# A change to a kernel

A Trainium2 kernel in raw Bass. Each change is traced through the code before it is run; then its result is given, and at the end why.

## The inputs

From the reference program:

~~~python
D_MODEL = 1024
BATCH = 1
SEQ = 256
DEPTH = 1
N_Q_HEADS = 16
N_KV_HEADS = 2
HEAD_DIM = 64
Q_PER_KV = N_Q_HEADS // N_KV_HEADS
WINDOW = 128
BLOCK = 128
ROPE_THETA = 500000.0
ROPE_DIM = HEAD_DIM // 4
ATTN_W = N_Q_HEADS * HEAD_DIM
KV_W = N_KV_HEADS * HEAD_DIM
CONV_CH = D_MODEL
CONV_WIDTH = 31
D_FF = 2816
PLE_DIM = 256
EPS = 1e-6
NEG_INF = -1e30
SPLIT_SIZES = (ATTN_W, KV_W, KV_W, 2 * CONV_CH, 2 * D_MODEL)
D_IN = sum(SPLIT_SIZES)
N_MOD = 9
GLA_HEADS = 4
GLA_DK = D_MODEL // 2
GLA_DV = D_MODEL
GLA_HK = GLA_DK // GLA_HEADS
GLA_HV = GLA_DV // GLA_HEADS
GLA_RANK = 16
GLA_TAU = 16.0
GLA_CHUNK = 64
FOX_HEADS = 16
FOX_HD = D_MODEL // FOX_HEADS
FOX_W = FOX_HEADS * FOX_HD
Q_BLOCK = 128
SPLITS = (GLA_DK, GLA_DK, GLA_DV, GLA_RANK, GLA_DV, FOX_W, FOX_W, FOX_W, FOX_HEADS, D_MODEL, D_MODEL)
IN_COLS = 2 * GLA_DK + 2 * GLA_DV + GLA_RANK + 3 * FOX_W + FOX_HEADS + 2 * D_MODEL
_drawn_inputs = setup_inputs
def setup_inputs(seed=0):
    out = dict(first_inputs(seed))
    for name, value in second_inputs(seed + 1).items():
        if name != "x":
            out[name + "_2"] = value
    return out
def setup_inputs(seed=0):
    import zlib
    import numpy as np
    out = dict(_drawn_inputs(seed))
    spreads = {}
    factors = {'mix_norm': 2.753,
     'q_norm': 8.0,
     'k_norm': 8.0,
     'sinks': 32.934,
     'dw_b': 4.133,
     'conv_ln_g': 3.019,
     'conv_ln_b': 8.0,
     'ffn2_norm': 3.12,
     'ple_gate_norm': 42.515,
     'g_post_2': 12.546,
     'b_a_2': 6.257,
     'b_f_2': 64.0,
     'g_gla_2': 29.6,
     'ple_norm': 6.191,
     'w_pb_2': 4.959}
    for name, (base, spread) in spreads.items():
        noise = np.random.default_rng([zlib.crc32(name.encode()), seed]).standard_normal(out[name].shape)
        drawn = base * np.exp(spread * noise) if base else spread * noise
        out[name] = __import__('jax').numpy.asarray(drawn.astype(out[name].dtype))
    for name, factor in factors.items():
        out[name] = (out[name] * factor).astype(out[name].dtype)
    return out
~~~

## The kernel

This version passes the check below. Parts that the changes do not touch are left out, as marked.

~~~python
from contextlib import ExitStack
import concourse.bass as bass
from concourse import mybir
F32 = mybir.dt.float32
F32R = mybir.dt.float32r
BF16 = mybir.dt.bfloat16
I32 = mybir.dt.int32
ALU = mybir.AluOpType
ACT = mybir.ActivationFunctionType
AX = mybir.AxisListType.X
P = 128
S = 256
T = S // P
D = 1024
KC = D // P
FF = 2816
FC = FF // P
HALF = 256
# ... lines 19 to 24 left out
TAPS = 31
# ... lines 26 to 31 left out
AUG = HD + 2
ROWS = ([("dw_w", i) for i in range(TAPS)] + [("dw_b", 0), ("conv_ln_g", 0), ("conv_ln_b", 0),
# ... lines 34 to 38 left out
NROW = len(ROWS)
C_ID, C_ONES, C_TRI, C_D, C_W, C_COS, C_SIN, C_GLA = 0, 128, 256, 384, 512, 640, 656, 672
# ... lines 41 to 62 left out
def two_blocks(nc, A, consts, out):
    ctx = ExitStack()
    with ctx:
        at = [nc.sbuf_base + 31 & ~31]
        def place(name, shape, dt=F32, base=None):
            size = 1
            for n in shape[1:]:
                size *= n
            size *= 2 if dt == BF16 else 4
            if base is None:
                base = at[0]
                at[0] += size + 31 & ~31
            return nc.alloc_sbuf_tensor_at(name, shape, dt, offset=base), base, base + (size + 31 & ~31)
        def keep(name, shape, dt=F32):
            return place(name, shape, dt)[0]
        raw = keep("raw", [P, RAW, UNIT])
        w_hi = keep("w_hi", [P, SPLIT, UNIT], F32R)
        w_lo = keep("w_lo", [P, SPLIT, UNIT], F32R)
        x = keep("x", [P, T, D])
        a_hi = keep("a_hi", [P, KC, S], F32R)
# ... lines 83 to 90 stand in the diff
        par = keep("par", [P, KC, NROW])
        csil = keep("csil", [P, KC])
        gain0 = keep("gain0", [P, KC])
        modA = keep("modA", [P, 3, KC])
        modB = keep("modB", [P, 3, KC])
        gq = keep("gq", [P, HD])
# ... lines 97 to 106 left out
        rs36 = keep("rs36", [P, 36])
        st = keep("st", [P, 4, 6, 4])
        nsink = keep("nsink", [P, NH])
        kd, KD0, _ = place("kd", [P, GH * S])
        b_lo_f, _, _ = place("b_lo_f", [P, 2 * S], F32, KD0)
        prod, _, _ = place("prod", [P, 4, S], F32, KD0)
# ... lines 113 to 120 stand in the diff
        h, _, _ = place("h", [P, T, D], F32, HB)
# ... lines 122 to 128 stand in the diff
        y, _, e = place("y", [P, KC, S], F32, e)
        qkv, Q0, e = place("qkv", [P, T, 1280], F32, e)
        gates, _, e = place("gates", [P, T, 2 * D], F32, e)
        assert e <= END, (e, END)
        qT, _, _ = place("qT", [P, KC, S], F32, ARENA)
        cf, _, _ = place("cf", [P, KC, S], F32, ARENA)
        ysq, _, e = place("ysq", [P, KC, S], F32, Q0)
        lnb, _, e = place("lnb", [P, 2, S], F32, e)
        lnt, _, _ = place("lnt", [P, 3, S], F32, B0)
        qsq, _, e = place("qsq", [P, T, 18, HD], F32, B0)
        rope, _, e = place("rope", [P, T, 4, 18, 8], F32, e)
        assert e <= GT0
        pr, _, e = place("pr", [P, 2, 512], F32, B0)
        pt, _, e = place("pt", [P, 2, 512], F32, e)
        kTz, _, e = place("kTz", [P, 2, 2, S], F32, e)
        kdup, _, e = place("kdup", [P, T, 2, 2, HD], F32, e)
        assert e <= GT0
        emb, _, e = place("emb", [P, T, D], F32, ARENA)
        grow, _, _ = place("grow", [P, D], F32, B0 + 4096)
        pin, _, _ = place("pin", [P, T, 256], F32, B0 + 12288)
        va, _, e = place("va", [P, T, D], F32, ARENA2)
        ra, _, e = place("ra", [P, T, D], F32, e)
        gates2, _, _ = place("gates2", [P, T, 2 * D], F32, ARENA2)
        qa, QA0, e = place("qa", [P, GH, S], F32, e)
        ka, _, e = place("ka", [P, GH, S], F32, e)
        ggla, _, e = place("ggla", [P, D], F32, e)
        bc, _, e = place("bc", [P, GH, S], F32, e)
        AT, _, e = place("AT", [P, 3, GH, P], F32, e)
        qb, _, e = place("qb", [AUG, NH, S], F32, e)
        kb, _, e = place("kb", [AUG, NH, S], F32, e)
        vb, _, e = place("vb", [P, T, D], F32, e)
        ga_ss, _, e = place("ga_ss", [P, 5, 8], F32, e)
        assert e <= nc.sbuf_usable_end
        glam, _, _ = place("glam", [P, NGLA, P], F32, GT0)
        zt, _, _ = place("zt", [P, T, 512], F32, B0)
        aug, _, e = place("aug", [P, T, 8, AUG], F32, B0)
        AUGB = e - B0
        ya, _, e = place("ya", [P, GH, S], F32, e)
        la, _, e = place("la", [P, GH, S], F32, e)
        assert e <= GT0
        dd, _, e = place("dd", [P, 2, 512], F32, B0 + AUGB)
        gtmp, _, e = place("gtmp", [P, 512], F32, e)
        qd, _, e = place("qd", [P, GH * S], F32, e)
        sm, _, e = place("sm", [P, T, 32], F32, e)
        lf, _, e = place("lf", [P, 3, T, NH], F32, e)
        Fc, _, e = place("Fc", [P, T, NH], F32, e)
        alT, _, e = place("alT", [16, S], F32, e)
        assert e <= GT0
        pr2, _, e = place("pr2", [P, 2, 512], F32, QA0)
        pt2, _, e = place("pt2", [P, 2, 512], F32, e)
        ps = ctx.enter_context(nc.psum_tensor("ps", [P, 8, 512], F32))
# ... lines 180 to 185 left out
        ident = const[:, C_ID:C_ID + P]
        ones = const[:, C_ONES:C_ONES + P]
        sems = {}
        def sem(name):
            if name not in sems:
                sems[name] = ctx.enter_context(nc.semaphore(name))
            return sems[name]
# ... lines 193 to 244 left out
        NU = len(units)
# ... lines 246 to 251 left out
        hi_ready, lo_ready, used = sem("w_hi_ready"), sem("w_lo_ready"), sem("unit_used")
# ... lines 253 to 255 left out
            def to(self, n):
                while self.at < min(n, NU):
                    self.part(self.at)
                    self.at += 1
        NORM = {"f0": 0, "mix": 1, "f1": 2, "gate": 3, "f2": 4, "mix2": 5, "f3": 6}
        TURN = {"f0": 0, "mix": 1, "att": 2, "merge": 3, "f1": 4, "gate": 5, "f2": 6, "mix2": 7, "oa": 8, "merge2": 9, "f3": 10}
        ONE_ROW = ["dw_b", "conv_ln_g", "conv_ln_b", "mix_norm", "ffn2_norm", "ple_gate_norm", "c_2"]
        MADE = {"merge": 0, "f2": 1, "mix2": 2, "oa": 3, "merge2": 4, "f3": 5}
        FOLDED = ["f0", "mix", "f1", "gate"]
        SCALE_ROW = {"mix": ("mix_norm", 0), "f1": ("ffn2_norm", 0), "gate": ("ple_gate_norm", 0)}
        def gain(key, c):
            if key == "f0":
                return gain0[:, c:c + 1]
            r = ROW[SCALE_ROW[key]]
# ... lines 270 to 275 stand in the diff
        TAP2 = 2 * TAPS
        READY = [10, 29]
        A0 = NMIX - 13
        ADA_F = 24
# ... lines 280 to 297 left out
        def _(sp):
            def load_unit(u):
                src, nk, n = units[u]
                if u >= RAW:
                    sp.wait_ge(lo_ready, u - RAW + 1)
                dst = raw[:, u % RAW, 0:nk * n].rearrange("p (c n) -> p c n", c=nk)
                if len(src) == 1:
                    sp.dma_start(dst, src[0]).then_inc(landed[u % RAW], 16)
# ... lines 306 to 313 stand in the diff
                sp.dma_start(out[0, t * P:(t + 1) * P, :], x[:, t, :]).then_inc(sem("out_stored"), 16)
            sp.wait_ge(sem("out_stored"), 16 * T)
        @block.gpsimd
        def _(pool):
            w_ada = A["w_ada_2"][0].rearrange("(c p) n -> c p n", p=P)
            def load_ada(i0, i1):
                for i in range(i0, i1):
                    m, k = i // KC, i % KC
# ... lines 322 to 327 stand in the diff
            rows += [((n, 0), 1, A[n][0:1, :]) for n in ONE_ROW]
# ... lines 329 to 346 stand in the diff
                    c = POOL_CH[g][j % 2]
                    pool.wait_ge(sem("conv_product"), TAP2 * g + 2 + j + 1)
                    if j >= 2:
                        pool.wait_ge(sem("pool_step"), i - 1)
                    pool.tensor_tensor(y[:, c, :], y[:, c, :], prod[:, i % 4, :], ALU.add).then_inc(sem("pool_step"), 1)
            load_ada(ADA_F + 3, ADA_F + 9)
# ... lines 353 to 359 stand in the diff
        @block.scalar
        def _(act):
            def hi_part(u):
                _, nk, n = units[u]
                act.wait_ge(landed[u % RAW], need[u])
                if u >= SPLIT:
                    act.wait_ge(used, u - SPLIT + 1)
                act.activation(w_hi[:, u % SPLIT, 0:nk * n], raw[:, u % RAW, 0:nk * n], ACT.Copy).then_inc(hi_ready, 1)
            w = Stream(hi_part)
            def norm_squares(key, junk):
# ... lines 370 to 384 stand in the diff
                    if key in FOLDED:
                        i = act.activation(hi[:, c, :], src, ACT.Copy, scale=gain(key, c))
                    elif key in MODS:
                        g = MODS[key]
                        i = act.activation(hi[:, c, :], src, ACT.Identity, scale=modA[:, g, c:c + 1], bias=modB[:, g, c:c + 1])
                    else:
                        i = act.activation(hi[:, c, :], src, ACT.Copy)
                    i.then_inc(sem("act_hi"), 1)
            def post_squares(key, junk, end=None):
                for t in range(T):
                    if end is not None and t == 0:
                        act.wait_ge(sem("first_tile"), POST[key] + 1)
                    elif end is not None:
                        act.wait_ge(used, end)
                    act.activation(junk[:, t, :], wide(t), ACT.Square, accum_out=pss[:, t:t + 1]).then_inc(sem("pss_ready"), 1)
            def ffn_part(f):
                up, dn = ffn[f]
                for j in range(UPB):
# ... lines 403 to 405 left out
                    if j == 0 and f == 0:
                        act.wait_ge(sem("par_ready"), 1)
                        act.activation(csil[:, :], par[:, :, ROW[("c_2", 0)]], ACT.Silu).then_inc(sem("csil_ready"), 1)
# ... lines 409 to 411 left out
                    act.wait_ge(used, up + 4 * j + 4)
                    for t in range(T):
                        if j >= 2:
                            act.wait_ge(sem("hid_ready"), f * UPB + j - 1)
                        act.activation(sg[:, j % 2, t, :], acc(t, j % 2)[:, 0:HALF], ACT.Silu,
# ... lines 417 to 422 stand in the diff
                act.activation(hid_hi[:, 2 * j:2 * j + 2, :].rearrange("p c n -> p (c n)"), ps[:, 4 + j % 2, :], ACT.Copy)\
                   .then_inc(sem("hid_hi_ready"), 1)
            def attention_part():
                for i in range(NG + 3):
# ... lines 427 to 436 left out
                    if 2 <= i < NG + 2:
# ... lines 438 to 440 left out
                        act.activation(pt2[:, i % 2, :], ps[:, i % 2, :], ACT.Copy).then_inc(sem("pt_ready"), 1)
                    if i - 3 in ENDS:
                        n, g = ENDS[i - 3]
                        act.wait_ge(sem("values_done"), i - 2)
                        act.activation(a_hi[:, 4 * g:4 * g + 4, n * P:(n + 1) * P], ps[:, 2 + g, :].rearrange("p (c q) -> p c q", q=P),
                                       ACT.Copy).then_inc(sem("att_hi"), 1)
# ... lines 447 to 450 left out
            def products(n, limit=2 * TAP2):
                for i in range(made[0], min(made[0] + n, limit)):
# ... lines 453 to 457 left out
                    if k == 0:
                        r = ROW[("dw_b", 0)]
                        ins = act.activation(y[:, c, :], src, ACT.Identity, scale=par[:, c, 0:1], bias=par[:, c, r:r + 1])
                    else:
# ... lines 462 to 464 left out
                        ins = act.activation(prod[:, j % 4, :], src, ACT.Copy, scale=par[:, c, k:k + 1])
                    ins.then_inc(sem("conv_product"), 1)
# ... lines 467 to 481 left out
            def take_turned(i):
                act.wait_ge(sem("a1_turned"), i + 1)
# ... lines 484 to 494 stand in the diff
            w.to(ffn[0][1] + FC + 4)
            folded_norm("mix")
            for slot in range(NMIX):
# ... lines 498 to 502 left out
                if i == 2 and p >= 1 and MIX[p - 1][0] == "conv":
                    j = MIX[p - 1][1]
                    act.wait_ge(sem("conv_turned"), j + 1)
                    act.activation(uT[:, 2 * j:2 * j + 2, TAPS - 1:], ps[:, 4 + j % 2, :].rearrange("p (c n) -> p c n", c=2),
                                   ACT.Copy).then_inc(sem("uT_ready"), 1)
# ... lines 508 to 519 left out
                act.wait_ge(used, M1 + slot + 1)
                if p == 0:
                    act.wait_ge(sem("rstd_ready"), NORM["mix"] + 1)
                for t in range(T):
# ... lines 524 to 528 left out
                    elif kind == "qkv":
                        n = 512 if j < 2 else 256
                        act.activation(qkv[:, t, 512 * j:512 * j + n], acc(t, p % 2)[:, 0:n], ACT.Copy, scale=r).then_inc(sem("mix_evac"), 1)
                    else:
                        act.activation(gates[:, t, 512 * j:512 * j + 512], acc(t, p % 2), ACT.Copy, scale=r).then_inc(sem("mix_evac"), 1)
            act.wait_ge(used, M1 + NMIX)
# ... lines 535 to 548 left out
            for c in range(KC):
                g, b = ROW[("conv_ln_g", 0)], ROW[("conv_ln_b", 0)]
                act.activation(cf[:, c, :], y[:, c, :], ACT.Silu, scale=par[:, c, g:g + 1], bias=par[:, c, b:b + 1]).then_inc(sem("cf_ready"), 1)
                if c % 2 == 1:
                    act.wait_ge(sem("cf_ready"), c + 1)
                    act.activation(b_hi[:, c - 1:c + 1, :], cf[:, c - 1:c + 1, :], ACT.Copy).then_inc(sem("b_hi_ready"), 1)
# ... lines 555 to 560 left out
            act.activation(b_hi[:, 0:2, :].rearrange("p c n -> p (c n)"), ps[:, 4, :], ACT.Copy).then_inc(sem("pin_hi"), 1)
# ... lines 562 to 569 left out
            for t in range(T):
                if t == 0:
                    act.wait_ge(sem("first_tile"), 1)
                else:
                    act.wait_ge(used, u_pg + KC)
# ... lines 575 to 583 left out
            def between(b):
                if b == 1:
                    act.wait_ge(sem("alow_turned"), 1)
                    act.activation(alT[:, :], ps[0:16, 6, 0:S], ACT.Copy).then_inc(sem("alT_ready"), 1)
# ... lines 588 to 591 left out
                if b in (2, 3):
                    act.wait_ge(sem("z_turned"), b - 1)
                    dst = (qa if b == 2 else ka)[:, :, :].rearrange("p h n -> p (h n)")
                    act.activation(dst, ps[:, 4:6, :].rearrange("p b n -> p (b n)"), ACT.Copy).then_inc(sem("qka_ready"), 1)
# ... lines 596 to 608 left out
            for b in range(13):
# ... lines 610 to 617 left out
                act.wait_ge(used, u1)
# ... lines 619 to 643 left out
            for b in range(4):
# ... lines 645 to 649 left out
                for e in ((0, 1) if b == 1 else (b,)):
                    act.wait_ge(used, G + 4 * e + 4)
# ... lines 652 to 664 left out
        def _(dve):
            def lo_part(u):
                _, nk, n = units[u]
                dve.wait_ge(hi_ready, u + 1)
                dve.tensor_tensor(w_lo[:, u % SPLIT, 0:nk * n], raw[:, u % RAW, 0:nk * n],
                                  w_hi[:, u % SPLIT, 0:nk * n].bitcast(F32), ALU.subtract).then_inc(lo_ready, 1)
            w = Stream(lo_part)
            steps = [0]
            def then(ins):
                steps[0] += 1
                ins.then_inc(sem("dve_step"), 1)
# ... lines 676 to 701 left out
            def row_scales(key):
                q = NORM[key]
                dve.wait_ge(sem("ss_ready"), 2 * q + 2)
                rsqrt(rstd[:, :], ss[:, :], 1.0 / D, small(rt), sem("rstd_ready"), q + 1)
            def add_to_x(key, factor):
                for n in range(2):
# ... lines 708 to 716 stand in the diff
                    if key in FOLDED:
                        i = dve.scalar_tensor_tensor(lo[:, c, :], src, gain(key, c), hf, ALU.mult, ALU.subtract)
                    elif key in MODS:
                        g = MODS[key]
                        then(dve.tensor_scalar(shifted(c), src, modA[:, g, c:c + 1], modB[:, g, c:c + 1], ALU.mult, ALU.add))
                        i = dve.tensor_tensor(lo[:, c, :], shifted(c), hf, ALU.subtract)
                    else:
                        i = dve.tensor_tensor(lo[:, c, :], src, hf, ALU.subtract)
                    i.then_inc(sem("act_lo"), 1)
            def shifted(c):
                return b_lo_f[:, (c % 2) * S:(c % 2 + 1) * S]
            def ffn_part(f):
                up, dn = ffn[f]
                for j in range(UPB):
                    w.to(up + 4 * j + 6)
                    if f == 0 and j == 0:
                        dve.wait_ge(sem("par_turned"), 1)
                        dve.tensor_copy(par[:, :, :].rearrange("p c r -> p (c r)"), ps[:, 7, 0:KC * NROW]).then_inc(sem("par_ready"), 1)
# ... lines 735 to 750 left out
                w.to(dn + 5)
                if f < 3:
                    ada_products(ADA_F * f + 2 * (UPB - 1), 2)
                hidden_lo(f, UPB - 1)
                w.to(dn + 6)
# ... lines 756 to 761 stand in the diff
                dve.wait_ge(sem("hid_hi_ready"), f * UPB + j + 1)
                dst, hf = (b[:, 2 * j:2 * j + 2, :].rearrange("p c n -> p (c n)") for b in (hid_lo, hid_hi))
                dve.tensor_tensor(dst, ps[:, 4 + j % 2, :], hf.bitcast(F32), ALU.subtract).then_inc(sem("hid_lo_ready"), 1)
            def ada_products(i0, n):
                for i in range(i0, i0 + n):
                    m, k = i // KC, i % KC
                    dve.wait_ge(sem(f"ada_landed{i % 3}"), 16 * (i // 3 + 1))
                    if k == 0:
# ... lines 770 to 773 left out
                        ins = dve.tensor_scalar(acc_m[:, m % 2, :], ada[:, i % 3, :], csil[:, 0:1], None, ALU.mult)
                    else:
                        dve.wait_ge(sem("ada_used"), i)
# ... lines 777 to 782 stand in the diff
                    g, kind = m // 3, m % 3
                    if kind == 0:
                        i = dve.tensor_tensor(modB[:, g, :], ps[:, 6, 0:KC], par[:, :, ROW[("b_ada_2", m)]], ALU.add)
                    elif kind == 1:
                        r = ROW[("g_pre_2", g)]
# ... lines 788 to 793 stand in the diff
            def add_post(key):
                n = POST[key]
                dve.wait_ge(sem("pss_ready"), 2 * n + 2)
                rsqrt(prs[:, :], pss[:, :], 1.0 / D, small(rt))
                for t in range(T):
                    then(dve.scalar_tensor_tensor(h[:, t, :], wide(t), prs[:, t:t + 1], GT[:, MODS[key], :], ALU.mult, ALU.mult))
                    dve.tensor_tensor(x[:, t, :], x[:, t, :], h[:, t, :], ALU.add).then_inc(sem("x_ready"), 2)
                dve.wait_ge(sem("x_ready"), x_count[key])
            x_count = {"f2": 20, "mix2": 24, "f3": 28}
            def attention_part():
                for i in range(NG + 3):
# ... lines 805 to 812 left out
                    if 1 <= i <= NG:
# ... lines 814 to 820 left out
                        dve.tensor_tensor(v, v, s[:, 5, 0:nh].unsqueeze(2).to_broadcast([P, nh, L]), ALU.mult).then_inc(sem("probs_ready"), 1)
                    if i - 3 in ENDS:
# ... lines 823 to 825 left out
                        dve.tensor_tensor(a_lo[sl], ps[:, 2 + g, :].rearrange("p (c q) -> p c q", q=P), a_hi[sl].bitcast(F32),
                                          ALU.subtract).then_inc(sem("att_lo"), 1)
            def heaviest(i):
# ... lines 829 to 837 left out
                dve.tensor_tensor(s[:, 4, 0:nh], sinkb[:, h0:h0 + nh], s[:, 1, 0:nh], ALU.add).then_inc(sem("a1_sink"), 1)
            def take_values(i):
# ... lines 840 to 847 left out
                dve.tensor_tensor(dst, src, s[:, 5, 0:nh].unsqueeze(2).to_broadcast([P, nh, HD]), ALU.mult).then_inc(sem("a1_evict"), 1)
            tapped = [0]
            def conv(n, limit=2 * TAP2):
                for i in range(tapped[0], min(tapped[0] + n, limit)):
# ... lines 852 to 859 left out
                    if k == 0:
                        r = ROW[("dw_b", 0)]
                        ins = dve.tensor_scalar(part, src, par[:, c, 0:1], par[:, c, r:r + 1], ALU.mult, ALU.add)
                    else:
                        dve.wait_ge(sem("conv_step"), i - 1)
                        ins = dve.scalar_tensor_tensor(y[:, c, :] if k == TAPS - 1 else part, src, par[:, c, k:k + 1], part, ALU.mult, ALU.add)
                    ins.then_inc(sem("conv_step"), 1)
# ... lines 867 to 870 left out
            def merge(buf, done):
                for n in range(2):
                    a, b = slice(512 * n, 512 * (n + 1)), slice(D + 512 * n, D + 512 * (n + 1))
                    for t in range(T):
                        dve.tensor_tensor(buf[:, t, b], behind(t)[:, a], buf[:, t, b], ALU.mult).then_inc(sem(done), 1)
# ... lines 876 to 889 stand in the diff
            w.to(ffn[0][1] + FC + 4)
            folded_norm("mix")
# ... lines 892 to 896 left out
            def shape_heads(part):
# ... lines 898 to 917 left out
                else:
# ... lines 919 to 922 left out
                    for t in range(T):
                        for g in range(2):
                            dve.tensor_copy(kdup[:, t, g, :, :], z[:, t, NH + g, :].unsqueeze(1).to_broadcast([P, 2, HD])).then_inc(sem("qk_ready"), 1)
                    dve.memset(kTz[:, :, :, :], 0.0).then_inc(sem("kTz_cleared"), 1)
            for slot in range(NMIX):
# ... lines 928 to 947 left out
                if i == 3 and MIX[p][0] == "conv":
                    j = MIX[p][1]
                    for t in range(T):
# ... lines 951 to 953 left out
                        ins = dve.scalar_tensor_tensor(cub[:, j % 2, t, :], acc(t, p % 2)[:, 0:HALF], rstd[:, t:t + 1],
                                                       csg[:, j % 2, t, :], ALU.mult, ALU.mult)
                    ins.then_inc(sem("cub_ready"), 1)
# ... lines 957 to 973 left out
            for c in range(KC):
                if c % 2 == 0:
                    dve.wait_ge(sem("b_hi_ready"), c // 2 + 1)
                dve.tensor_tensor(b_lo[:, c, :], cf[:, c, :], b_hi[:, c, :].bitcast(F32), ALU.subtract).then_inc(sem("b_ready"), 1)
            w.to(u_cp + 4)
            dve.wait_ge(used, u_cp)
# ... lines 980 to 983 left out
            dve.wait_ge(used, u_wo)
# ... lines 985 to 988 left out
            dve.wait_ge(used, ffn[1][0])
# ... lines 990 to 994 left out
            dve.tensor_tensor(b_lo[:, 0:2, :].rearrange("p c n -> p (c n)"), ps[:, 4, :],
                              b_hi[:, 0:2, :].rearrange("p c n -> p (c n)").bitcast(F32), ALU.subtract).then_inc(sem("pin_lo"), 1)
            dve.wait_ge(used, ffn[1][1] + FC)
# ... lines 998 to 1023 left out
            def masked(i):
# ... lines 1025 to 1030 left out
                for tile in range(T):
                    src = ps[:, 4 + tile, :].rearrange("p (h n) -> p h n", n=P)
                    if i == 0:
                        ins = dve.tensor_tensor(AT[:, tile, :, :], src, m, ALU.mult)
                    else:
                        then(dve.tensor_tensor(tmp, src, m, ALU.mult))
                        ins = dve.tensor_tensor(AT[:, tile, :, :], AT[:, tile, :, :], tmp, ALU.add)
# ... lines 1038 to 1059 left out
            for b in range(13):
# ... lines 1061 to 1069 left out
                if b == 2:
                    dve.wait_ge(sem("lnf_ready"), 1)
                    dve.scalar_tensor_tensor(lf[:, 2, :, :], lf[:, 0, :, :], 0.0, lf[:, 1, :, :], ALU.min, ALU.subtract).then_inc(sem("lf_ready"), 1)
# ... lines 1073 to 1129 left out
            dve.wait_ge(used, u_pb)
# ... lines 1131 to 1133 left out
            dve.wait_ge(used, u_wo2)
# ... lines 1135 to 1145 left out
        def _(pe):
# ... lines 1147 to 1149 left out
            def col_unit(u, k0, dst, hi=a_hi, lo=a_lo, midway=None):
# ... lines 1151 to 1161 left out
                i.then_inc(used, 1)
            def row_unit(u, kc, last, hi, lo, bank=0, early=False):
                pe.wait_ge(lo_ready, u + 1)
                for t in range(T):
                    a = [v[:, kc, t * P:(t + 1) * P] for v in (hi, lo)]
                    for x_, w_ in ((0, w_hi), (0, w_lo), (1, w_hi)):
                        for n in range(2):
                            i = pe.matmul(ps[:, bank + 2 * t + n, :], a[x_], slot(u, w_, 0, D, 512 * n, 512 * (n + 1)),
                                          start=kc == 0 and x_ == 0 and w_ is w_hi, stop=kc == last and x_ == 1)
# ... lines 1171 to 1178 stand in the diff
                        pe.wait_ge(sem("h_ready"), 4 * MADE[key] + b + 2)
                    if key in FOLDED and key != "f0" and b % 2 == 0:
                        pe.wait_ge(sem("x_ready"), 4 * (NORM[key] - 1) + b + 2)
                    for c in range(2 * b, 2 * b + 2):
                        for t in range(T):
                            i = pe.transpose(ps[:, banks(key)[b], (c % 2) * S + t * P:(c % 2) * S + (t + 1) * P], src[:, t, c * P:(c + 1) * P], ident)
                    i.then_inc(sem("turned"), 1)
            def act_ready(key, kc):
                pe.wait_ge(sem("act_lo"), 8 * TURN[key] + kc + 1)
            def ffn_part(f):
                up, dn = ffn[f]
                for j in range(UPB):
# ... lines 1191 to 1205 stand in the diff
                for k in range(FC):
                    if k == 2:
                        turn_hidden(f, UPB - 1)
                    if f == 1 and k == 8:
                        pe.wait_ge(sem("pin_landed"), 16)
                        pe.wait_ge(sem("hid_lo_ready"), f * UPB + UPB)
                        for c in range(2):
                            for t in range(T):
                                i = pe.transpose(ps[:, 4, c * S + t * P:c * S + (t + 1) * P], pin[:, t, c * P:(c + 1) * P], ident)
                        i.then_inc(sem("pin_turned"), 1)
                    pe.wait_ge(sem("hid_lo_ready"), f * UPB + k // 2 + 1)
                    if k == 0:
# ... lines 1218 to 1224 stand in the diff
                for n in (1, 0):
                    if n == 0:
# ... lines 1227 to 1232 left out
                i.then_inc(used, 1)
            def turn_hidden(f, j):
# ... lines 1235 to 1237 left out
                for c in range(2):
                    for t in range(T):
                        i = pe.transpose(ps[:, 4 + j % 2, c * S + t * P:c * S + (t + 1) * P], hid[:, j % 2, t, c * P:(c + 1) * P], ident)
# ... lines 1241 to 1256 stand in the diff
                    i.then_inc(sem("mod_summed"), 1)
            def attention_part():
# ... lines 1259 to 1336 left out
            def q_turn(c):
# ... lines 1338 to 1344 left out
                    pe.wait_ge(sem("uT_ready"), 5)
                for k in range(2 * c, 2 * c + 2):
# ... lines 1347 to 1355 stand in the diff
                kind, j = MIX[p]
                if kind == "conv":
# ... lines 1358 to 1360 left out
            for step in range(NMIX):
# ... lines 1362 to 1386 left out
                if i == 1 and p >= 1 and MIX[p - 1][0] == "conv":
# ... lines 1388 to 1391 left out
                    for c in range(2):
                        for t in range(T):
                            ins = pe.transpose(ps[:, 4 + j % 2, c * S + t * P:c * S + (t + 1) * P],
                                               cub[:, j % 2, t, c * P:(c + 1) * P], ident)
                    ins.then_inc(sem("conv_turned"), 1)
# ... lines 1397 to 1430 left out
            def gla_scores(i):
                if i >= 1:
                    pe.wait_ge(sem("decayed"), i)
                if i == NSTEP - 1:
                    for q in range(GH):
                        ins = pe.matmul(ps[:, 4, q * P:(q + 1) * P], kd[:, q * S:q * S + P], qd[:, q * S + P:(q + 1) * S], start=True, stop=True)
                else:
                    for tile in range(T):
                        for q in range(GH):
# ... lines 1440 to 1444 left out
                            ins = pe.matmul(ps[:, 4 + tile, q * P:(q + 1) * P], k_, q_, start=True, stop=True)
                ins.then_inc(sem("gla_scores"), 1)
            for b in range(13):
# ... lines 1448 to 1454 left out
                for i in range(4):
# ... lines 1456 to 1458 left out
                    if b == 1:
                        pe.wait_ge(sem("mix2_evac"), 2)
                        for t in range(T):
                            ins = pe.transpose(ps[0:16, 6, t * P:(t + 1) * P], sm[:, t, 0:16], ident)
                        ins.then_inc(sem("alow_turned"), 1)
                    if b in (2, 3):
# ... lines 1465 to 1467 left out
                        for q in range(GH):
                            for t in range(T):
                                ins = pe.transpose(ps[:, 4 + q // 2, (q % 2) * S + t * P:(q % 2) * S + (t + 1) * P],
                                                   zt[:, t, q * P:(q + 1) * P], ident)
                        ins.then_inc(sem("z_turned"), 1)
                    if b == 2:
                        pe.wait_ge(sem("alT_ready"), 1)
                        for q in range(GH):
                            ins = pe.matmul(ps[:, 6 + q // 2, (q % 2) * S:(q % 2 + 1) * S], wa2[:, q * P:(q + 1) * P], alT[:, :],
# ... lines 1477 to 1485 left out
                    if 8 <= b <= 11:
# ... lines 1487 to 1495 left out
                        for q in range(8):
                            for t in range(T):
                                ins = pe.transpose(ps[0:AUG, 4 + q // 2, (q % 2) * S + t * P:(q % 2) * S + (t + 1) * P],
# ... lines 1499 to 1510 left out
            for t in range(T):
                for q in range(GH):
                    dst = ps[:, 4 + 2 * t + q // 2, (q % 2) * GDV:(q % 2 + 1) * GDV]
                    v = [va[:, s, q * GDV:(q + 1) * GDV] for s in range(T)]
                    if t == 0:
                        ins = pe.matmul(dst, AT[:, 0, q, :], v[0], start=True, stop=True)
                    else:
                        pe.matmul(dst, AT[:, 2, q, :], v[0], start=True, stop=False)
                        ins = pe.matmul(dst, AT[:, 1, q, :], v[1], start=False, stop=True)
# ... lines 1520 to 1550 left out
def kernel(**inputs):
# ... lines 1552 to 1563 left out
    consts = nc.dram_tensor("shape_constants_dram", table.shape, _mybir.dt.float32, kind="ExternalInput").ap()
# ... lines 1565 to 1568 left out
~~~

## The check

Each version is built for the chip and then run in the instruction-level simulator with its race detector on. The run must end, and the outputs must be finite and agree with the reference within bounds. A version can fail by a data race, a semaphore race, a deadlock, NaN or inf, wrong values, a read of memory that it has not written, or a refusal by the build. The simulator fills memory that was never written with NaN and refuses most reads of bytes that still belong to an earlier tile.

## Change 1, to the kernel above

~~~diff
--- before.py
+++ after.py
@@ -83,8 +83,11 @@
         a_lo = keep("a_lo", [P, KC, S], F32R)
         b_hi, B0, _ = place("b_hi", [P, KC, S], F32R)
         b_lo = keep("b_lo", [P, KC, S], F32R)
+        m_hi, _, e = place("m_hi", [P, D], F32R, B0)
+        m_lo, _, _ = place("m_lo", [P, D], F32R, e)
         GT, GT0, _ = place("GT", [P, 3, D])
         const = keep("const", [P, C_GLA])
+        onesr = keep("onesr", [P, P], F32R)
         identb = keep("identb", [P, P], BF16)
         maskD = keep("maskD", [P, P], BF16)
         maskWD = keep("maskWD", [P, 2 * P], BF16)
@@ -113,8 +116,8 @@
         ARENA2 = at[0]
         ada = keep("ada", [P, 3, D])
         acc_m = keep("acc_m", [P, 2, D])
-        brow = keep("brow", [3, D])
-        ARENA = at[0]
+        brow = keep("brow", [1, D])
+        ARENA = at[0] + 127 & ~127
         hid_hi, _, e = place("hid_hi", [P, FC, S], F32R, ARENA)
         hid_lo, _, e = place("hid_lo", [P, FC, S], F32R, e)
         HB = e
@@ -122,7 +125,8 @@
         sg, _, e = place("sg", [P, 2, T, HALF], F32, HB)
         hid, _, END = place("hid", [P, 2, T, HALF], F32, e)
         assert END <= nc.sbuf_usable_end, (END, nc.sbuf_usable_end)
-        prow, _, _ = place("prow", [NROW, D], F32, ARENA)
+        prow, _, e = place("prow", [NROW, D], F32, ARENA)
+        grow8, _, _ = place("grow8", [KC, P], F32, e)
         csg, _, e = place("csg", [P, 2, T, HALF], F32, ARENA)
         cub, _, e = place("cub", [P, 2, T, HALF], F32, e)
         uT, _, e = place("uT", [P, KC, S + TAPS - 1], F32, e)
@@ -270,6 +274,8 @@
             return par[:, c, r:r + 1]
         MODS = {"f2": 0, "mix2": 1, "f3": 2}
         FFN = ["f0", "f1", "f2", "f3"]
+        XQ = 4
+        XW = D // XQ
         POST = {"emb": 0, "f2": 1, "mix2": 2, "f3": 3}
         POOL_CH = [(0, 2), (4, 6)]
         VECT_CH = [(1, 3), (5, 7)]
@@ -306,8 +312,12 @@
                 else:
                     sp.dma_start(dst[:, :, 0:n // 2], src[0]).then_inc(landed[u % RAW], 16)
                     sp.dma_start(dst[:, :, n // 2:n], src[1]).then_inc(landed[u % RAW], 16)
-            sp.dma_start(x[:, :, :], A["x"][0].rearrange("(t p) d -> p t d", p=P)).then_inc(sem("x_landed"), 16)
-            for u in range(NU):
+            xs = A["x"][0].rearrange("(t p) d -> p t d", p=P)
+            for i in range(XQ):
+                c = slice(i * XW, (i + 1) * XW)
+                sp.dma_start(x[:, :, c], xs[:, :, c]).then_inc(sem(f"x_landed{i}"), 16)
+                load_unit(i)
+            for u in range(XQ, NU):
                 load_unit(u)
             for t in range(T):
                 sp.wait_ge(sem("x_ready"), 24 + 2 * (t + 1))
@@ -322,6 +332,11 @@
                     if i >= 3:
                         pool.wait_ge(sem("ada_used"), i - 2)
                     pool.dma_start(ada[:, i % 3, :], w_ada[k, :, m * D:(m + 1) * D]).then_inc(sem(f"ada_landed{i % 3}"), 16)
+            def load_brow(g):
+                if g >= 1:
+                    pool.wait_ge(sem("brow_used"), g)
+                m = 3 * g + 2
+                pool.dma_start(brow[:, :], A["b_ada_2"][0:1, m * D:(m + 1) * D]).then_inc(sem("brow_landed"), 16)
             v = A["b_ada_2"][0].rearrange("(g k d) -> g k d", g=3, k=3)
             rows = [(("dw_w", 0), TAPS, A["dw_w"][0]), (("g_pre_2", 0), 3, A["g_pre_2"][0])]
             rows += [(("b_ada_2", 3 * g), 2, v[g, 0:2, :]) for g in range(3)]
@@ -329,18 +344,18 @@
             for key, n, src in rows:
                 i = ROW[key]
                 pool.dma_start(prow[i:i + n, :], src).then_inc(sem("prow_landed"), 16)
+            pool.wait_ge(used, 2)
             for dst, src in ((gq, "q_norm"), (gk, "k_norm"), (sinkb, "sinks"), (bfb, "b_f_2")):
                 pool.dma_start(dst[:, :], A[src][0].partition_broadcast(P)).then_inc(sem("small_landed"), 16)
             pool.dma_start(baT[:, :], A["b_a_2"][0].rearrange("(h p) -> p h", p=P), allow_slow_non_contiguous=True)\
                 .then_inc(sem("small_landed"), 16)
             pool.dma_start(wa2[:, :], A["w_a2_2"][0]).then_inc(sem("small_landed"), 16)
-            pool.wait_ge(used, 2)
             load_ada(0, 3)
             for g in range(3):
                 pool.dma_start(GT[:, g, :], A["g_post_2"][0, g].partition_broadcast(P)).then_inc(sem("gpost_landed"), 16)
-                m = 3 * g + 2
-                pool.dma_start(brow[g:g + 1, :], A["b_ada_2"][0:1, m * D:(m + 1) * D]).then_inc(sem("gpost_landed"), 16)
+            load_brow(0)
             load_ada(3, ADA_F + 3)
+            load_brow(1)
             for g in range(2):
                 for j in range(TAP2 - 2):
                     i = (TAP2 - 2) * g + j
@@ -353,7 +368,9 @@
             pool.wait_ge(used, u_wo)
             pool.dma_start(pin[:, :, :], A["p"][0, 0].rearrange("(t p) d -> p t d", p=P)).then_inc(sem("pin_landed"), 16)
             pool.dma_start(grow[:, :], A["ple_norm"][0].partition_broadcast(P)).then_inc(sem("grow_landed"), 16)
-            load_ada(ADA_F + 9, 3 * ADA_F)
+            load_ada(ADA_F + 9, 2 * ADA_F + 3)
+            load_brow(2)
+            load_ada(2 * ADA_F + 3, 3 * ADA_F)
             pool.wait_ge(sem("x_ready"), 20)
             pool.dma_start(glam[:, :, :], consts[:, C_GLA:NCONST].rearrange("p (m n) -> p m n", n=P)).then_inc(sem("glam_landed"), 16)
             pool.dma_start(ggla[:, :], A["g_gla_2"][0].partition_broadcast(P)).then_inc(sem("glam_landed"), 16)
@@ -370,15 +387,18 @@
                 q = NORM[key]
                 for t in range(T):
                     if q == 0:
-                        act.wait_ge(sem("x_landed"), 16)
+                        for i in range(XQ):
+                            act.wait_ge(sem(f"x_landed{i}"), 16)
                     else:
                         act.wait_ge(sem("x_ready"), 4 * q if key in FOLDED else 4 * q - 2 + 2 * t)
                     if TURN[key] > 0:
                         act.wait_ge(sem("turned"), 4 * TURN[key])
                     act.activation(junk[:, t, :], x[:, t, :], ACT.Square, accum_out=ss[:, t:t + 1]).then_inc(sem("ss_ready"), 1)
-            def turned_hi(key, hi=a_hi):
+            def turned_hi(key, hi=a_hi, units_between=False):
                 k = TURN[key]
                 for c in range(KC):
+                    if units_between and c % 2 == 0:
+                        w.to(c // 2)
                     if c % 2 == 0:
                         act.wait_ge(sem("turned"), 4 * k + c // 2 + 1)
                     src = ps[:, banks(key)[c // 2], (c % 2) * S:(c % 2 + 1) * S]
@@ -417,6 +437,10 @@
                                        scale=rstd[:, t:t + 1] if f < 2 else 1.0).then_inc(sem("silu_ready"), 1)
                 w.to(dn + 5)
                 hidden_hi(f, UPB - 1)
+                w.to(dn + 7)
+                if f < 3:
+                    act.wait_ge(sem("brow_used"), f + 1)
+                    act.activation(m_hi[:, :], acc_m[:, (3 * f + 2) % 2, :], ACT.Copy).then_inc(sem("gate_hi"), 1)
                 w.to(dn + FC + 3)
             def hidden_hi(f, j):
                 act.wait_ge(sem("hid_turned"), f * UPB + j + 1)
@@ -484,11 +508,13 @@
                 if i >= 2:
                     act.wait_ge(sem("a1_values"), i - 1)
                 act.activation(pt[:, i % 2, :], ps[:, 5, :], ACT.Copy).then_inc(sem("a1_pt"), 1)
-            act.dma_start(const[:, :], consts[:, 0:C_GLA]).then_inc(sem("const_landed"), 16)
-            act.dma_start(gain0[:, :], A["ffn1_norm"][0].rearrange("(c p) -> p c", p=P), allow_slow_non_contiguous=True)\
-               .then_inc(sem("gain0_landed"), 16)
-            act.wait_ge(sem("gain0_landed"), 16)
-            turned_hi("f0")
+            act.dma_start(ident, consts[:, C_ID:C_ID + P]).then_inc(sem("ident_landed"), 16)
+            act.dma_start(grow8[:, :], A["ffn1_norm"][0].rearrange("(c p) -> c p", p=P)).then_inc(sem("gain0_landed"), 16)
+            act.dma_start(const[:, P:], consts[:, P:C_GLA]).then_inc(sem("const_landed"), 16)
+            act.wait_ge(sem("ident_landed"), 16)
+            act.activation(csil[:, :], ident[:, 0:KC], ACT.Copy)
+            act.wait_ge(sem("gain0_ready"), 1)
+            turned_hi("f0", units_between=True)
             w.to(4)
             norm_squares("f0", h)
             ffn_part(0)
@@ -708,9 +734,11 @@
                     for t in range(T):
                         c = slice(512 * n, 512 * (n + 1))
                         dve.scalar_tensor_tensor(x[:, t, c], acc(t, n), factor, x[:, t, c], ALU.mult, ALU.add).then_inc(sem("x_ready"), 1)
-            def turned_lo(key, hi=a_hi, lo=a_lo):
+            def turned_lo(key, hi=a_hi, lo=a_lo, units_between=False):
                 k = TURN[key]
                 for c in range(KC):
+                    if units_between and c % 2 == 0:
+                        w.to(c // 2)
                     dve.wait_ge(sem("act_hi"), 8 * k + c // 2 * 2 + 2)
                     src = ps[:, banks(key)[c // 2], (c % 2) * S:(c % 2 + 1) * S]
                     hf = hi[:, c, :].bitcast(F32)
@@ -756,6 +784,9 @@
                 if f < 3:
                     ada_products(ADA_F * f + 2 * UPB, 2)
                 w.to(dn + 7)
+                if f < 3:
+                    gate_lo(f)
+                w.to(dn + 9)
                 take_mods(FFN[f], UPB + 1)
                 w.to(dn + FC + 3)
             def hidden_lo(f, j):
@@ -777,6 +808,14 @@
                         ins = dve.scalar_tensor_tensor(acc_m[:, m % 2, :], ada[:, i % 3, :], csil[:, k:k + 1], acc_m[:, m % 2, :],
                                                        ALU.mult, ALU.add)
                     ins.then_inc(sem("ada_used"), 1)
+                    if m % 3 == 2 and k == KC - 1:
+                        g = m // 3
+                        dve.wait_ge(sem("brow_landed"), 16 * (g + 1))
+                        dve.wait_ge(sem("ada_used"), i + 1)
+                        dve.tensor_tensor(acc_m[0:1, m % 2, :], acc_m[0:1, m % 2, :], brow[:, :], ALU.add).then_inc(sem("brow_used"), 1)
+            def gate_lo(f):
+                dve.wait_ge(sem("gate_hi"), f + 1)
+                dve.tensor_tensor(m_lo[:, :], acc_m[:, (3 * f + 2) % 2, :], m_hi[:, :].bitcast(F32), ALU.subtract).then_inc(sem("gate_lo"), 1)
             def take_mods(key, j):
                 for m in MOD_AT.get((key, j), ()):
                     dve.wait_ge(sem("mod_summed"), m + 1)
@@ -788,6 +827,8 @@
                         then(dve.tensor_tensor(modA[:, g, :], ps[:, 6, 0:KC], par[:, :, ROW[("b_ada_2", m)]], ALU.add))
                         i = dve.scalar_tensor_tensor(modA[:, g, :], modA[:, g, :], 1.0, par[:, :, r], ALU.add, ALU.mult)
                     else:
+                        if g == 0:
+                            dve.wait_ge(sem("gpost_landed"), 48)
                         i = dve.scalar_tensor_tensor(GT[:, g, :], ps[:, 6:8, :].rearrange("p b n -> p (b n)"),
                                                      1.0 if g == 1 else 0.5, GT[:, g, :], ALU.mult, ALU.mult)
                     i.then_inc(sem("mod_taken"), 1)
@@ -876,14 +917,18 @@
                     for t in range(T):
                         dve.wait_ge(sem(done), 2 * n + t + 1)
                         dve.tensor_tensor(buf[:, t, a], buf[:, t, a], buf[:, t, b], ALU.add).then_inc(sem("h_ready"), 1)
+            dve.wait_ge(sem("gain0_turned"), 1)
+            dve.tensor_copy(gain0[:, :], ps[:, 1, 0:KC]).then_inc(sem("gain0_ready"), 1)
+            dve.wait_ge(sem("gain0_ready"), 1)
+            turned_lo("f0", units_between=True)
+            w.to(4)
+            row_scales("f0")
             dve.wait_ge(sem("const_landed"), 16)
+            dve.tensor_copy(onesr[:, :], ones).then_inc(sem("onesr_ready"), 1)
             dve.tensor_copy(identb[:, :], ident).then_inc(sem("mask_ready"), 1)
             dve.tensor_copy(maskD[:, :], const[:, C_D:C_D + P]).then_inc(sem("mask_ready"), 1)
             dve.tensor_copy(maskWD[:, 0:P], const[:, C_W:C_W + P]).then_inc(sem("mask_ready"), 1)
             dve.tensor_copy(maskWD[:, P:], const[:, C_D:C_D + P]).then_inc(sem("mask_ready"), 1)
-            turned_lo("f0")
-            w.to(4)
-            row_scales("f0")
             ffn_part(0)
             dve.wait_ge(used, ffn[0][1] + FC)
             add_to_x("f0", 0.5)
@@ -1171,8 +1216,10 @@
                     if t == 0 and early:
                         i.then_inc(sem("first_tile"), 1)
                 i.then_inc(used, 1)
-            def turn(key, src):
-                for b in range(4):
+            def turn(key, src, pieces=range(4)):
+                for b in pieces:
+                    if key == "f0":
+                        pe.wait_ge(sem(f"x_landed{b}"), 16)
                     if key == "att" and b >= 2:
                         pe.wait_ge(sem("act_lo"), 8 * TURN["att"] + 2 * b - 2)
                     if key in MADE and b % 2 == 0:
@@ -1191,15 +1238,18 @@
                     if j >= 2:
                         pe.wait_ge(sem("hid_ready"), f * UPB + j - 1)
                     for i in range(4):
+                        if f == 0 and j == 0 and i in (1, 2):
+                            turn("f0", x, (i + 1,))
                         if j == 0:
                             act_ready(FFN[f], 2 * i + 1)
                         col_unit(up + 4 * j + i, 2 * i, lambda t: acc(t, j % 2))
+                        if f == 0 and j == 0 and i == 3:
+                            pe.wait_ge(sem("const_landed"), 16)
+                            pe.wait_ge(sem("prow_landed"), 16 * (5 + len(ONE_ROW)))
+                            for c in range(KC):
+                                ins = pe.transpose(ps[:, 7, c * NROW:(c + 1) * NROW], prow[:, c * P:(c + 1) * P], ident[0:NROW, 0:NROW])
+                            ins.then_inc(sem("par_turned"), 1)
                         if i == 1:
-                            if f == 0 and j == 0:
-                                pe.wait_ge(sem("prow_landed"), 16 * (5 + len(ONE_ROW)))
-                                for c in range(KC):
-                                    ins = pe.transpose(ps[:, 7, c * NROW:(c + 1) * NROW], prow[:, c * P:(c + 1) * P], ident[0:NROW, 0:NROW])
-                                ins.then_inc(sem("par_turned"), 1)
                             if j >= 1:
                                 turn_hidden(f, j - 1)
                             sum_mods(FFN[f], j)
@@ -1218,7 +1268,7 @@
                         first_down(f, dn)
                         continue
                     row_unit(dn + k, k, FC - 1, hid_hi, hid_lo, early=f >= 2 and k == FC - 1)
-                    if k == 3:
+                    if k == 5:
                         sum_mods(FFN[f], UPB + 1)
             def first_down(f, u):
                 pe.wait_ge(lo_ready, u + 1)
@@ -1241,16 +1291,17 @@
                 i.then_inc(sem("hid_turned"), 1)
             def sum_mods(key, j):
                 for m in MOD_AT.get((key, j), ()):
-                    pe.wait_ge(sem("ada_used"), KC * (m + 1))
+                    if m % 3 < 2:
+                        pe.wait_ge(sem("ada_used"), KC * (m + 1))
                     if m >= 1:
                         pe.wait_ge(sem("mod_taken"), m)
                     if m % 3 == 2:
-                        if m == 2:
-                            pe.wait_ge(sem("gpost_landed"), 96)
+                        pe.wait_ge(sem("gate_lo"), m // 3 + 1)
+                        pe.wait_ge(sem("onesr_ready"), 1)
                         for n in range(2):
                             c = slice(512 * n, 512 * (n + 1))
-                            pe.matmul(ps[:, 6 + n, :], ones, acc_m[:, m % 2, c], start=True, stop=False)
-                            i = pe.matmul(ps[:, 6 + n, :], ident[0:3, m // 3:m // 3 + 1].to_broadcast([3, P]), brow[:, c], start=False, stop=True)
+                            pe.matmul(ps[:, 6 + n, :], onesr[:, :], m_hi[:, c], start=True, stop=False)
+                            i = pe.matmul(ps[:, 6 + n, :], onesr[:, :], m_lo[:, c], start=False, stop=True)
                     else:
                         for c in range(KC):
                             i = pe.matmul(ps[:, 6, c:c + 1], acc_m[:, m % 2, c * P:(c + 1) * P], ones[:, 0:1], start=True, stop=True)
@@ -1347,9 +1398,10 @@
                     for t in range(T):
                         i_ = pe.transpose(ps[:, Q_BANKS[c], (k % 2) * S + t * P:(k % 2) * S + (t + 1) * P], qkv[:, t, k * P:(k + 1) * P], ident)
                 i_.then_inc(sem("q_turned"), 1)
-            pe.wait_ge(sem("const_landed"), 16)
-            pe.wait_ge(sem("x_landed"), 16)
-            turn("f0", x)
+            pe.wait_ge(sem("ident_landed"), 16)
+            pe.wait_ge(sem("gain0_landed"), 16)
+            pe.transpose(ps[:, 1, 0:KC], grow8[:, :], ident[0:KC, 0:KC]).then_inc(sem("gain0_turned"), 1)
+            turn("f0", x, range(2))
             ffn_part(0)
             turn("mix", x)
             def evacuated(p):
~~~

### Trace

1. The hunks in order:
   - SBUF places: `m_hi`, `m_lo` laid over `B0`; new `onesr`; `brow` cut to one row; `ARENA` rounded up; `grow8` placed after `prow`.
   - SP: x loaded in four column pieces on `x_landed0..3`, interleaved with units 0 to 3.
   - Pool: `load_brow(g)` on `brow_landed`; the wait on `used` 2 moved before the small loads; `gpost_landed` now counts only 3 loads.
   - ACT: norm waits on four semaphores; `units_between`; the `gate_hi` split after `w.to(dn + 7)`; start-up loads of `ident`, `grow8` and the rest of `const`; an early `csil` write.
   - DVE: `gate_lo`; the brow add into `acc_m`; `gain0` copied from bank 1; the mask copies and `onesr` later.
   - PE: `turn` in pieces; the par transposes moved to i == 3; `sum_mods(..., UPB + 1)` moved to k == 5; gate sums as two F32R matmuls; the `gain0` transpose.

2. x pieces: piece i covers columns 256i to 256i+255, which are chunks 2i and 2i+1. `turn` piece b transposes exactly those chunks after `x_landed{b}` reaches 16. `norm_squares` waits for all four. Each semaphore has one DMA, so no count mixes completions. Closed.

3. Can the start-up loop lock? PE turns pieces 0 and 1, then unit 0 needs `act_lo` 2 and `lo_ready` 1. ACT runs c = 0, 1, then `w.to(1)` at c = 2; DVE runs the same order. PE turns piece 2 before unit 1, piece 3 before unit 2. ACT at c = 4 calls `w.to(2)`, needing only unit 1 landed, then `turned` 3, which PE gives after unit 0. At c = 6 it takes unit 2 and needs `turned` 4, which comes after unit 1. Unit 3 follows from `w.to(4)`. No cycle.

4. `gain0`: `grow8` is [8, 128] at ARENA + 4096, beside `prow` at ARENA to ARENA + 4095, so the two loads are disjoint. The transpose waits for `ident_landed` and `gain0_landed`, DVE copies bank 1 rows after `gain0_turned`, and ACT waits `gain0_ready`. DVE itself waits it too. Chunk c of the vector lands in column c, as before. Any later matmul in bank 1 comes after `act_lo`, which follows that copy in DVE order. Closed.

5. Par transposes use bank 7. If piece 3 of f0 sits there, unit 3 was preceded by `act_ready(..., 7)`, meaning all eight lo chunks are taken, so the bank is free. `const_landed` and `prow_landed` 16·12 precede the transposes. The early `csil` write reads `ident` after `ident_landed`; the real Silu overwrites it later on the same engine, behind its wait on `par_ready`. DVE reads after `csil_ready`.

6. `brow`: `load_brow(0)` writes, DVE waits `brow_landed` 16, adds into partition 0 after `ada_used` i+1, i = 23. `load_brow(1)` waits `brow_used` 1, `load_brow(2)` waits 2, needing i = 47. Pool has by then issued through i = 50, and i = 50 waits only for `ada_used` 48. No lock. Summing all 128 partitions with ones then adds the bias once to each output row, as the old third matmul did.

7. Gate handshake at f: DVE finishes products 24f+23 before `w.to(dn + 7)`; ACT waits `brow_used` f+1, writes `m_hi`, raises `gate_hi`; DVE writes `m_lo`, raises `gate_lo`; PE sums at k == 5. Units dn+0 to dn+5 are already consumed by PE there, and ACT and DVE need no later unit consumed to reach the gate. `acc_m` slot (3f+2) % 2 is read by both before the next products on DVE. The operands are F32R on both sides, written by engines. `onesr_ready` is waited for. Closed.

8. Who else lives at B0 while `m_hi` and `m_lo` are written? `b_hi` is 8·256·4 = 8192 bytes, so `m_hi` is B0 to B0+4095 and `m_lo` is B0+4096 to B0+8191. The unchanged line reads `grow, _, _ = place("grow", [P, D], F32, B0 + 4096)`: 4096 bytes, exactly `m_lo`. `pin` begins at B0+12288, outside.

9. When is `grow` live? Pool runs `pool.wait_ge(used, u_wo)`, loads `pin`, then `pool.dma_start(grow[:, :], A["ple_norm"][0].partition_broadcast(P)).then_inc(sem("grow_landed"), 16)`. `u_wo` precedes `ffn[1]`, since DVE waits `used, u_wo` before `used, ffn[1][0]`. `grow` holds the `ple_norm` row, the post gain for the "emb" step; its reading line is left out, but `POST` key "emb" and the x step between f1 and f2 place it after `ffn_part(1)`.

10. Does `gate_lo(1)` fall inside that life? f = 1 satisfies `f < 3`; during its down projection DVE executes `dve.tensor_tensor(m_lo[:, :], acc_m[:, 1, :], m_hi..., ALU.subtract)`, as (3·1+2) % 2 = 1. Its products i = 46 and 47 come from `load_ada(ADA_F + 9, ...)`, issued by Pool after the `grow` load. So the grow DMA is issued earlier, and DVE overwrites the row.

11. Is the DMA's write ordered before the DVE write? `gate_lo` waits only `gate_hi`; ACT waited `brow_used`; DVE waited `ada_landed` and `brow_landed`, each counting its own DMA. PE's `pin_landed` wait is at k == 8, after k == 5, and concerns another DMA. No printed wait on `grow_landed` lies on this path. The Trainium skill's DMA page says two DMAs on one queue are not ordered in completion, so later ada loads landing prove nothing about `grow`. Two writers of B0+4096 onward are unordered: a data race. Were it ordered by an unseen wait, the emb step would multiply by the low part of the gate sums, giving wrong values.

12. Other B0 users: `pin_hi` and `pin_lo` of f = 1 come after the gate steps on ACT and DVE, and PE has then passed k == 5. For f = 0 and f = 2 no DMA into B0 is seen in flight. Only the f = 1 overlap stands.

13. Weighing: the overlap of `m_lo` and `grow` is certain in bytes and in program position. The race against the grow load is met first, at `gate_lo(1)`; wrong values are the fallback if the checker regards that DMA as complete. The forecast is a data race.

Verdict before the run: it fails with a data race (chance of passing: 5 in 100).

### Result

The version read memory that it had not written, or went out of bounds.

~~~text
RuntimeError: Attempt to read data for sbuf tensor grow_115 (id: 72) accessed memory that's potentially conflicting with
  - m_lo_58 (line 75, 
~~~

## Trying a fix

Steps 8 to 10 found it: `m_lo_58` overwrote `grow_115` (id 72); the refusal came at the read of `grow`, not as step 11's race. The message is cut after `line 75,`. `m_lo` needs other bytes: B0+8192 to B0+12287, between `grow` and `pin`.

~~~diff
--- before.py
+++ after.py
@@ -85,5 +85,5 @@
         b_lo = keep("b_lo", [P, KC, S], F32R)
         m_hi, _, e = place("m_hi", [P, D], F32R, B0)
-        m_lo, _, _ = place("m_lo", [P, D], F32R, e)
+        m_lo, _, _ = place("m_lo", [P, D], F32R, B0 + 8192)
         GT, GT0, _ = place("GT", [P, 3, D])
         const = keep("const", [P, C_GLA])
~~~

`m_lo` then ends where `pin` begins, and `m_hi` ends where `grow` begins. The new overlap is the first two chunks of `b_lo`, written as `pin_lo` after the transposes at k == 8, behind the gate sums at k == 5. The mixing tiles there likely follow matmul results issued later. No space is added. A fault in the second block, hidden until now, remains the main risk. Chance of passing: 85 in 100.

The patched version passed the check.

The run confirms that the overlap was the fault: the patched version passes, though it was not run on a chip. The patch cures it and gives up no part of the change. "The new overlap is the first two chunks of `b_lo`" is false: 4096 bytes cover four chunks, and `kTz`, for one, also lies there. The order of the mixing tiles was guessed from left-out lines.

## Why change 1 failed

The deciding rule is the check's own: most reads are refused when their bytes belong to another tensor. Before the change the gate sums read `acc_m` directly, so no gate tile was written over the gain row between its load and its read.

The refusal is the simulator's; on a chip, by the code's addresses, `m_lo` would replace the `ple_norm` row before its use, so wrong gains would be applied (not run).

The trace in hindsight. Steps 8 to 10 found the true overlap and the true order. Step 11 went wrong in ranking its results. It took "No printed wait on `grow_landed` lies on this path" as proof of a race, and named "wrong values" as the only fallback, although the check's text says that the simulator refuses most reads of bytes that still belong to an earlier tile.

Step 11 also said that later `ada` landings "prove nothing". The Trainium skill's DMA page says that on SWDGE all 16 engines post the increment, and that each increment lands only after every earlier write from its engine. DVE waits for full counts of `ada` loads that Pool issued after `grow`, so the page points towards order. The same page still advises waiting on the first DMA's own semaphore, and two data writes, even in one ring, are not ordered by themselves. The failing run reported no race on these bytes.

Step 13 repeated the wrong ranking. Step 6 called the old bias matmul the third; in the diff it was the second of two for each half, a slip that does not affect the result.

To carry over. When a new scratch tile is laid over a reused buffer, compare its byte range with every other placement that reaches those bytes, and follow each tile, the new one included, from its first write to its last read. If another tile's write falls between them and is ordered with that tile's accesses, weigh the simulator's refused read before a race or wrong values.
